# A change to a kernel

A Trainium2 kernel in Tile for eight cores. Each change is traced through the code before it is run; then its result is given, and at the end why.

## The inputs

From the reference program:

~~~python
D_MODEL = 1024
BATCH = 1
SEQ = 256
DEPTH = 2
ATT_HEADS = 8
ATT_HEAD_DIM = 64
ATT_WIDTH = ATT_HEADS * ATT_HEAD_DIM
POOL_GROUPS = 4
POOL_GROUP_DIM = 64
POOL_WIDTH = POOL_GROUPS * POOL_GROUP_DIM
POOL_WINDOWS = (2, 4, 8, 16)
HGRN_HEADS = 4
HGRN_KEY_DIM = 64
HGRN_VAL_DIM = 64
HGRN_WIDTH = HGRN_HEADS * HGRN_KEY_DIM
MIX_WIDTH = ATT_WIDTH + POOL_WIDTH + HGRN_HEADS * HGRN_VAL_DIM
DILATED_GROUPS = ((128, 1), (512, 4), (2048, 16))
NUM_BUCKETS = 32
MAX_DISTANCE = 1024
HGRN_CHUNK = 64
D_FF = 2816
IN_SPLITS = (ATT_WIDTH, ATT_WIDTH, ATT_WIDTH, POOL_WIDTH,
             HGRN_WIDTH, HGRN_HEADS * HGRN_VAL_DIM, HGRN_WIDTH, HGRN_WIDTH,
             HGRN_HEADS * HGRN_VAL_DIM)
IN_COLS = sum(IN_SPLITS)
EPS = 1e-6
NEG = -1e30
kernel_name = "hybrid_dilated_pool_hgrn2_encoder"
_drawn_inputs = setup_float32
def setup_float32(seed: int = 0) -> dict:
    key = jax.random.key(0)
    ks = jax.random.split(key, 20)
    nrm = lambda k, shape, sc: jax.random.normal(k, shape, jnp.float32) * sc
    return {
        "x": nrm(ks[0], (BATCH, SEQ, D_MODEL), 1.0),
        "ffn1_norm": 1.0 + nrm(ks[1], (DEPTH, D_MODEL), 0.1),
        "ffn1_w_gate": nrm(ks[2], (DEPTH, D_MODEL, D_FF), D_MODEL ** -0.5),
        "ffn1_w_up": nrm(ks[3], (DEPTH, D_MODEL, D_FF), D_MODEL ** -0.5),
        "ffn1_w_down": nrm(ks[4], (DEPTH, D_FF, D_MODEL), D_FF ** -0.5),
        "mix_norm": 1.0 + nrm(ks[5], (DEPTH, D_MODEL), 0.1),
        "w_in": nrm(ks[6], (DEPTH, D_MODEL, IN_COLS), D_MODEL ** -0.5),
        "q_norm": 1.0 + nrm(ks[7], (DEPTH, ATT_HEADS, ATT_HEAD_DIM), 0.1),
        "k_norm": 1.0 + nrm(ks[8], (DEPTH, ATT_HEADS, ATT_HEAD_DIM), 0.1),
        "rel_bias": nrm(ks[9], (NUM_BUCKETS, ATT_HEADS), 0.5),
        "pool_w": nrm(ks[10], (DEPTH, POOL_GROUPS, POOL_GROUP_DIM, POOL_GROUP_DIM), POOL_GROUP_DIM ** -0.5),
        "pool_scale": 1.0 + nrm(ks[11], (DEPTH, POOL_WIDTH), 0.1),
        "hgrn_lb_logits": nrm(ks[12], (2, DEPTH, HGRN_WIDTH), 1.0),
        "hgrn_norm": 1.0 + nrm(ks[13], (DEPTH, HGRN_VAL_DIM), 0.1),
        "w_out": nrm(ks[14], (DEPTH, MIX_WIDTH, D_MODEL), MIX_WIDTH ** -0.5),
        "ffn2_norm": 1.0 + nrm(ks[15], (DEPTH, D_MODEL), 0.1),
        "ffn2_w_gate": nrm(ks[16], (DEPTH, D_MODEL, D_FF), D_MODEL ** -0.5),
        "ffn2_w_up": nrm(ks[17], (DEPTH, D_MODEL, D_FF), D_MODEL ** -0.5),
        "ffn2_w_down": nrm(ks[18], (DEPTH, D_FF, D_MODEL), D_FF ** -0.5),
    }
def setup_float32(seed=0):
    import zlib
    import numpy as np
    out = dict(_drawn_inputs(seed))
    spreads = {}
    factors = {'q_norm': 4.349, 'k_norm': 4.621}
    for name, (base, spread) in spreads.items():
        noise = np.random.default_rng([zlib.crc32(name.encode()), seed]).standard_normal(out[name].shape)
        drawn = base * np.exp(spread * noise) if base else spread * noise
        out[name] = __import__('jax').numpy.asarray(drawn.astype(out[name].dtype))
    for name, factor in factors.items():
        out[name] = (out[name] * factor).astype(out[name].dtype)
    return out
def setup_inputs():
    return {k: jnp.asarray(v).astype(jnp.bfloat16) for k, v in setup_float32(0).items()}
~~~

## The kernel

This version passes the check below. Parts that the changes do not touch are left out, as marked.

~~~python
import math
import ml_dtypes
import numpy as np
import concourse.bass as bass
from concourse import mybir
bf = mybir.dt.bfloat16
f32 = mybir.dt.float32
u8 = mybir.dt.uint8
ALU = mybir.AluOpType
AF = mybir.ActivationFunctionType
A3 = ("core_a", "core_b", "hbm")
G8 = [list(range(8))]
EPS = 1e-6
BF = ml_dtypes.bfloat16
EXPT = "natural_log_exp_and_others"
FFT = ((0, 128), (128, 128), (256, 96))
ZMIN = -10.0
CH = 32
SUB = 16
NCH = 256 // CH
def input_shard_spec():
    col = (None, None, A3)
# ... lines 23 to 36 left out
def _tables():
    rel = np.arange(512) - 255
    cnt = (np.abs(rel) <= 64).astype(int) + (rel % 4 == 0) + (rel % 16 == 0)
    oh = np.zeros((34, 512), np.float32)
    oh[_bucket(rel), np.arange(512)] = 1.0
    lc = np.where(cnt > 0, np.log(np.maximum(cnt, 1)), -1e30)
    oh[32] = lc.astype(BF).astype(np.float32)
    oh[33] = np.where(cnt > 0, lc - oh[32], 0.0)
    t = np.arange(256)
    pool = np.zeros((4, 256, 256), np.float32)
    for g, w in enumerate((2, 4, 8, 16)):
        lo = np.clip(t - w // 2, 0, 256)
        hi = np.clip(t + w - w // 2, 0, 256)
        pool[g] = ((t[:, None] >= lo) & (t[:, None] < hi)) / (hi - lo) - np.eye(256)
    i = np.arange(128)
    sub, blk, odd = i // SUB, i // CH, (i // SUB) % 2
    s, c = i[:, None], i[None]
    same = sub[:, None] == sub[None]
    cross = blk[:, None] == blk[None]
    m1f = (same & (s <= c) & (odd[None] == 0)) | (cross & (odd[None] == 1) & (odd[:, None] == 0))
    m1b = (same & (s >= c) & (odd[None] == 1)) | (cross & (odd[None] == 0) & (odd[:, None] == 1))
    m2f = (same & (s <= c))[:, odd == 1]
    m2b = (same & (s >= c))[:, odd == 0]
    msk = np.concatenate([m1f, m1b, m2f, m2b], 1).astype(np.uint8)
    cb = np.zeros((128, 128 + 128 // CH), np.float32)
    cb[:, 0:128] = (i[:, None] // 64 == i[None] // 64) / 64.0
    cb[:, 128:] = i[:, None] // CH == np.arange(128 // CH)[None]
    sg = np.stack([np.where(i < 64, 1.0, -1.0), np.where(i < 64, -1.0, 1.0)], 1).astype(np.float32)
    return oh.astype(BF), pool.reshape(1024, 256).astype(BF), msk, cb.astype(BF), sg
class K:
    def __init__(self, tc, ins, outs):
        self.tc, self.nc, self.ins, self.outs = tc, tc.nc, ins, outs
        self.n = self.xi = 0
        self.pend = []
        self.loads = []
    def tile(self, shape, dt, name):
        return self.cp.tile(shape, dt, name=name)
    def wt(self, shape, dt, tag, bufs=2):
        self.n += 1
        return self.wp.tile(shape, dt, name=f"{tag}_{self.n}", tag=tag, bufs=bufs)
    def bank(self, dt=f32, tag="b"):
        self.n += 1
        return self.ps.tile([128, 512 if dt == f32 else 1024], dt, name=f"{tag}{self.n}", tag=tag, bufs=2 if tag == "d" else 3)
    def dep(self, inst, prev, cls):
        self.tc.add_manual_dep(
            inst.ins, prev.ins.name, mybir.DependencyInfo(cls, mybir.DependencyReason.DATA), reason="order")
    def table(self, name):
        self.nc.scalar.preload_act_table_set(name)
    def load(self, n, gate=None):
        for _ in range(min(n, len(self.loads))):
            out, src = self.loads.pop(0)()
            d = self.nc.sync.dma_start(out=out, in_=src)
            if gate is not None:
                self.dep(d, gate, mybir.DependencyClass.Sync)
    def load_ffn(self, nm, l):
        ins = self.ins
        W = {}
        def alloc():
            W["g"] = self.wt([128, 8, 352], bf, "wg", 3)
            W["u"] = self.wt([128, 8, 352], bf, "wu", 3)
            W["d"] = self.wt([128, 3, 1024], bf, "wd", 3)
        def piece(key, k0):
            def go():
                if not W:
                    alloc()
                if key != "d":
                    src = ins[f"{nm}_w_{'gate' if key == 'g' else 'up'}"][l].rearrange("(k p) f -> p k f", p=128)
                    return W[key][:, k0:k0 + 2, :], src[:, k0:k0 + 2, :]
                w = FFT[k0][1]
                return W["d"][0:w, k0, :], ins[f"{nm}_w_down"][l][128 * k0:128 * k0 + w, :]
            return go
        self.loads += [piece("u", k) for k in (0, 2, 4, 6)] + [piece("g", k) for k in (0, 2, 4, 6)]
        self.loads += [piece("d", k) for k in range(3)]
        return W
    def load_mix(self, l):
        ins, pid, h2 = self.ins, self.pid, self.h2
        m = {}
        wi = m["wi"] = self.tile([128, 8, 512], bf, f"wi{l}")
        wo = m["wo"] = self.tile([128, 1024], bf, f"wo{l}")
        src = ins["w_in"][l].rearrange("(k p) f -> p k f", p=128)
        cols = [(128, 2304 + h2 * 64, 64), (192, 2560 + h2 * 64, 64),
                (320, 1024 + pid * 64, 64), (384, 2048 + pid * 32, 32), (416, 2048 + 32 + h2 * 128 - pid * 32, 32),
                (448, 1536 + pid * 32, 32), (480, 2816 + pid * 32, 32),
                (0, pid * 64, 64), (64, 512 + pid * 64, 64), (256, 1792 + h2 * 64, 64)]
        def piece(o, s, w):
            return lambda: (wi[:, :, o:o + w], src[:, :, bass.ds(s, w)])
        wsrc = ins["w_out"][l]
        self.loads.append(lambda: (wo[64:96, :], wsrc[bass.ds(768 + pid * 32, 32), :]))
        self.loads += [piece(*c) for c in cols]
        self.loads.append(lambda: (wo[0:64, :], wsrc[bass.ds(pid * 64, 64), :]))
        return m
    def consts(self):
        nc = self.nc
        self.table("silu_and_others")
        self.idb = self.tile([128, 128], bf, "idb")
        self.idf = self.tile([128, 128], f32, "idf")
        for t in (self.idb, self.idf):
            nc.gpsimd.memset(t[:], 0.0)
            nc.gpsimd.affine_select(out=t[:], in_=t[:], compare_op=ALU.not_equal, fill=1.0,
                                    base=0, pattern=[[-1, 128]], channel_multiplier=1)
        self.onesb = self.tile([128, 128], bf, "onesb")
        nc.vector.memset(self.onesb[:], 1.0)
        self.onesf = self.tile([128, 128], f32, "onesf")
        nc.vector.memset(self.onesf[:], 1.0)
        self.mhalf = self.tile([128, 1], f32, "mhalf")
        nc.vector.memset(self.mhalf[:], -0.5)
        self.o1024 = self.tile([128, 1], bf, "o1024")
        nc.vector.memset(self.o1024[:], 1.0 / 1024)
    def load_x(self):
        nc, ins, q = self.nc, self.ins, self.nc.sync
        x = ins["x"][0].rearrange("(a p) d -> p a d", p=128)
        self.xt = self.wt([128, 2, 1024], bf, "Dx", 1)
        self.gx = self.wt([128, 1024], bf, "S", 1)
        self.xo = self.tile([128, 2, 128], bf, "xo")
        q.dma_start(out=self.xt[:, 0, :], in_=x[:, 0, :])
        q.dma_start(out=self.gx[:], in_=ins["ffn1_norm"][0:1, :].to_broadcast([128, 1024]))
    def load_own(self):
        nc, ins, q = self.nc, self.ins, self.nc.sync
        x = ins["x"][0].rearrange("(a p) d -> p a d", p=128)
        q.dma_start(out=self.xt[:, 1, :], in_=x[:, 1, :])
        q.dma_start(out=self.xo[:], in_=x[:, :, bass.ds(self.pid * 128, 128)])
        self.gnb = self.tile([128, 6], bf, "gn")
        for i, nm in enumerate(("ffn1_norm", "mix_norm", "ffn2_norm")):
            q.dma_start(out=self.gnb[:, 2 * i:2 * i + 2],
                        in_=ins[nm].rearrange("l d -> d l")[bass.ds(self.pid * 128, 128), :])
    def x_src(self, a):
        nc = self.nc
        ss = self.wt([128, 1], f32, "ss")
        sq = self.wt([128, 1024], bf, "xsq", 1)
        nc.scalar.activation(sq[:], self.xt[:, a, :], AF.Square, scale=1.0 / 32, accum_out=ss[:])
        xg = self.wt([128, 1024], bf, "xg")
        nc.vector.tensor_tensor(out=xg[:], in0=self.xt[:, a, :], in1=self.gx[:], op=ALU.mult)
        nc.vector.tensor_scalar(out=ss[:], in0=ss[:], scalar1=EPS, scalar2=None, op0=ALU.add)
        st = self.stat_pre(ss)
        p = self.bank(bf)
        for k in range(8):
            nc.tensor.transpose(p[:, k * 128:k * 128 + 128], xg[:, k * 128:k * 128 + 128], self.idb[:])
        hT = self.wt([128, 1024], bf, "hT")
        nc.vector.tensor_copy(hT[:, 0:512], p[:, 0:512])
        nc.scalar.copy(hT[:, 512:1024], p[:, 512:1024])
        return (lambda k: hT[:, k * 128:k * 128 + 128]), st
    def own(self):
        nc = self.nc
        self.h = [None, None]
        self.gn = self.tile([128, 6], f32, "gnf")
        nc.vector.tensor_copy(self.gn[:], self.gnb[:])
        for a in range(2):
            po = self.bank(bf, "d")
            nc.tensor.transpose(po[:, 0:128], self.xo[:, a, :], self.idb[:])
            self.h[a] = self.wt([128, 128], f32, "h", 6)
            nc.vector.tensor_copy(self.h[a][:], po[:, 0:128])
    def load_consts(self):
        nc, ins, pid, h2, q = self.nc, self.ins, self.pid, self.h2, self.nc.sync
        oh, pool, msk, cb, sg = _tables()
        ohd = nc.inline_tensor(oh, name="ohtab")
        poold = nc.inline_tensor(pool, name="pooltab")
        mskd = nc.inline_tensor(msk, name="msktab")
        cbd = nc.inline_tensor(cb, name="cbtab")
        sgd = nc.inline_tensor(sg, name="sgtab")
        self.oh = self.wt([34, 512], bf, "o2", 1)
        self.rb = self.tile([32, 1], bf, "rb")
        self.msk = self.tile([128, 384], u8, "msk")
        self.cb = self.tile([128, 128 + 128 // CH], bf, "cb")
        self.bo, self.bmask = self.cb[:, 0:128], self.cb[:, 128:]
        self.sg = self.tile([128, 2], f32, "sg")
        self.pm = self.tile([128, 2, 256], bf, "pm")
        self.lg = self.tile([128, 2], bf, "lg")
        q.dma_start(out=self.oh[:], in_=ohd[:])
        q.dma_start(out=self.rb[:], in_=ins["rel_bias"][:, bass.ds(pid, 1)])
        q.dma_start(out=self.msk[:], in_=mskd[:])
        q.dma_start(out=self.cb[:], in_=cbd[:])
        q.dma_start(out=self.sg[:], in_=sgd[:])
        q.dma_start(out=self.pm[:], in_=poold[bass.ds(h2 * 256, 256), :].rearrange("(a p) t -> p a t", p=128))
        for d in range(2):
            q.dma_start(out=self.lg[64 * d:64 * d + 64, :],
                        in_=ins["hgrn_lb_logits"][d].rearrange("l c -> c l")[bass.ds(h2 * 64, 64), :])
    def load_small(self, l, m):
        ins, pid, h2, q = self.ins, self.pid, self.h2, self.nc.sync
        gb = m["gb"] = self.tile([128, 2], bf, f"gqk_b{l}")
        q.dma_start(out=gb[0:64, 0:1], in_=ins["q_norm"][l].rearrange("h d -> d h")[:, bass.ds(pid, 1)])
        q.dma_start(out=gb[64:128, 0:1], in_=ins["k_norm"][l].rearrange("h d -> d h")[:, bass.ds(pid, 1)])
        q.dma_start(out=gb[64:96, 1:2], in_=ins["hgrn_norm"][l].rearrange("(d o) -> d o", o=1)[bass.ds(pid % 2 * 32, 32), :])
        pw = m["pw"] = self.tile([32, 64], bf, f"pw{l}")
        q.dma_start(out=pw[:], in_=ins["pool_w"][l].rearrange("g c d -> (g c) d")[bass.ds(pid * 32, 32), :])
        psc = m["psc"] = self.tile([64, 1], bf, f"psc{l}")
        q.dma_start(out=psc[:], in_=ins["pool_scale"][l].rearrange("(d o) -> d o", o=1)[bass.ds(h2 * 64, 64), :])
        wop = m["wop"] = self.wt([64, 1024], bf, "wop", 1)
        q.dma_start(out=wop[:], in_=ins["w_out"][l][bass.ds(512 + h2 * 64, 64), :])
    def small_mix(self, m):
        nc = self.nc
        gb = m["gb"]
        g = m["gqk"] = self.wt([128, 2], f32, "gqk", 2)
        nc.vector.tensor_scalar(out=g[0:64, 0:1], in0=gb[0:64, 0:1], scalar1=0.125, scalar2=None, op0=ALU.mult)
        nc.vector.tensor_copy(g[64:128, 0:1], gb[64:128, 0:1])
        nc.vector.tensor_copy(g[64:96, 1:2], gb[64:96, 1:2])
        wo = m["wo"]
        nc.gpsimd.tensor_scalar(out=wo[64:96, :], in0=wo[64:96, :], scalar1=g[64:96, 1:2], scalar2=None, op0=ALU.mult)
        pscf = self.wt([64, 1], f32, "pscf")
        nc.vector.tensor_copy(pscf[:], m["psc"][:])
        pt = self.bank(bf, "d")
        nc.tensor.transpose(pt[0:64, 0:32], m["pw"][:], self.idb[0:32, 0:32])
        pwT = self.wt([64, 32], bf, "pwT")
        nc.vector.tensor_scalar(out=pwT[:], in0=pt[0:64, 0:32], scalar1=pscf[:], scalar2=None, op0=ALU.mult)
        for hh in range(2):
            pp = self.bank(tag="d")
            nc.tensor.matmul(pp[96:128, :], pwT[:], m["wop"][:, hh * 512:hh * 512 + 512], start=True, stop=True)
            nc.scalar.copy(m["wo"][96:128, hh * 512:hh * 512 + 512], pp[96:128, :])
    def bias_table(self):
        nc = self.nc
        tb = self.tile([34, 128], bf, "tb")
        nc.gpsimd.memset(tb[:], 1.0)
        rbf = self.tile([32, 1], f32, "rbf")
        nc.vector.tensor_copy(rbf[:], self.rb[:])
        nc.vector.tensor_scalar(out=tb[0:32, :], in0=tb[0:32, :], scalar1=rbf[:], scalar2=None, op0=ALU.mult)
        pb = self.bank(tag="d")
        nc.tensor.matmul(pb[:], tb[:], self.oh[:], start=True, stop=True)
        vb = self.wt([128, 512], f32, "xg", 2)
        nc.scalar.copy(vb[:], pb[:])
        dr = nc.dram_tensor("bias_scratch", [128 * 512], f32)
        nc.sync.dma_start(out=dr[:].rearrange("(p f) -> p f", p=128), in_=vb[:])
        self.T = self.tile([128, 384], f32, "Tbias")
        nc.sync.dma_start(out=self.T[:], in_=bass.AP(dr, 127, [[511, 128], [1, 384]]))
    def lower_bounds(self):
        nc = self.nc
        df = self.tile([128, 1], f32, "lbd")
        nc.vector.tensor_tensor(out=df[:], in0=self.lg[:, 0:1], in1=self.lg[:, 1:2], op=ALU.subtract)
        nc.vector.tensor_scalar(out=df[:], in0=df[:], scalar1=60.0, scalar2=None, op0=ALU.min)
        ex = self.tile([128, 1], f32, "lbe")
        nc.scalar.activation(ex[:], df[:], AF.Exp)
        nc.vector.tensor_scalar(out=ex[:], in0=ex[:], scalar1=1.0, scalar2=None, op0=ALU.add)
        lb1 = self.tile([128, 1], f32, "lb1")
        nc.vector.reciprocal(lb1[:], ex[:])
        om1 = self.tile([128, 1], f32, "om1")
        nc.vector.tensor_scalar(out=om1[:], in0=lb1[:], scalar1=-1.0, scalar2=1.0, op0=ALU.mult, op1=ALU.add)
        no1 = self.tile([128, 1], f32, "no1")
        nc.vector.tensor_scalar(out=no1[:], in0=om1[:], scalar1=-1.0, scalar2=None, op0=ALU.mult)
        self.lb = (lb1, om1, no1)
    def zero_tiles(self):
        nc = self.nc
        z = self.zt = {}
        self.ones = self.tile([128, 128], bf, "ones_scan")
        nc.gpsimd.memset(self.ones[:], 1.0)
        for nm, shp, dt in (("C", [128, 257], f32), ("qhf", [128, 256], bf), ("qhb", [128, 256], bf),
                            ("q2f", [128, 128], bf), ("q2b", [128, 128], bf), ("afb", [128, 2, 352], bf),
                            ("kh", [128, 256], bf), ("Ds", [128, NCH], f32), ("dE", [128, NCH, 3], f32)):
            z[nm] = self.tile(shp, dt, "z" + nm)
            nc.gpsimd.memset(z[nm][:], 0.0)
        z["vblk"] = self.tile([128, 2, 64, NCH // 2], bf, "zvblk")
    def stat_pre(self, ms, mix=False):
        nc = self.nc
        r = self.wt([128, 1], f32, "rcol", 4)
        nc.gpsimd.tensor_tensor(out=r[:], in0=ms[:], in1=self.mhalf[:], op=ALU.pow)
        dv = None
        if mix:
            dv = self.wt([128, 128], bf, "dv", 4)
            nc.vector.tensor_scalar(out=dv[:], in0=self.idf[:], scalar1=ms[:], scalar2=EPS, op0=ALU.mult, op1=ALU.mult)
        dg = self.wt([128, 128], f32, "diag")
        nc.vector.tensor_scalar(out=dg[:], in0=self.idf[:], scalar1=r[:], scalar2=None, op0=ALU.mult)
        return r, dg, dv
    def stat_mm(self, st):
        nc = self.nc
        p = self.bank(tag="d")
        self.g_stat = nc.tensor.matmul(p[:, 0:128], self.onesf[:], st[1][:], start=True, stop=True)
        R = self.wt([128, 128], f32, "R", 4)
        nc.scalar.copy(R[:], p[:, 0:128])
        return R
    def ss_of(self, ev):
        nc = self.nc
        ss = self.wt([128, 1], f32, "ss")
        self.g_ss = nc.vector.tensor_reduce(out=ss[:], in_=ev[:, :, ev.shape[2] - 1], axis=mybir.AxisListType.X, op=ALU.add)
        return ss
    def bv(self, ev):
        return ev[:, :, 0:64].bitcast(bf)
    def a2a(self, part):
        i = self.xi
        self.xi += 1
        rv = self.abuf.pop(0)
        self.cc.remote_dma_broadcast_einops(rv[:], part[:], remote_sem=self.cc.sems[i], rearrange="R p S f -> S p R f")
        self.cc.wait_inc(self.cc.sems[i], 16, acquire=[rv[:]])
        return rv
    def bcast(self, pay):
        i = self.xi
        self.xi += 1
        rv = self.bbuf.pop(0)
        self.cc.remote_dma_broadcast_einops(rv[:], pay[:], remote_sem=self.cc.sems[i], repeat="R p f -> S p R f")
        self.cc.wait_inc(self.cc.sems[i], 16, acquire=[rv[:]])
        return rv
    def out_proj(self, lhs, rhs, nk, mid=None):
        nc = self.nc
        part = self.wt([128, 8, 128], bf, "part", 3)
        for j0, j1, eng in ((0, 3, "a"), (3, 6, "v"), (6, 8, "a")):
            p = self.bank(tag="m")
            for j in range(j0, j1):
                for t in range(nk):
                    nc.tensor.matmul(p[:, (j - j0) * 128:(j - j0) * 128 + 128], lhs(t, j), rhs(t), start=(t == 0), stop=(t == nk - 1))
            dst = part[:, j0:j1, :].rearrange("p j f -> p (j f)")
            (nc.scalar.copy if eng == "a" else nc.vector.tensor_copy)(dst, p[:, 0:(j1 - j0) * 128])
            if j0 == 0 and mid:
                mid()
        return self.a2a(part)
    def red_mm(self, rv):
        p = self.bank(tag="d")
        for r in range(8):
            self.g_red = self.nc.tensor.matmul(p[:, 0:128], self.idb[:], rv[:, r, :], start=(r == 0), stop=(r == 7))
        return p
    def red_ev(self, a, p, coef, gi):
        nc = self.nc
        if gi is None:
            pay = self.wt([128, 128], bf, "payf", 2)
            nc.vector.scalar_tensor_tensor(out=pay[:], in0=p[:, 0:128], scalar=coef, in1=self.h[a][:], op0=ALU.mult, op1=ALU.add)
            return lambda: self.bcast(pay)
        hn = self.wt([128, 128], f32, "h", 6)
        nc.vector.scalar_tensor_tensor(out=hn[:], in0=p[:, 0:128], scalar=coef, in1=self.h[a][:], op0=ALU.mult, op1=ALU.add)
        self.h[a] = hn
        lo = gi in (2, 3)
        n = 129 if lo else 65
        pt = self.wt([128, n], f32, f"pay{n}", 2)
        pay = pt[:, 0:64].bitcast(bf)
# ... lines 355 to 360 left out
        def send():
            nc.tensor.matmul(p[:, 256:257], sq[:], self.o1024[:], start=True, stop=True)
            nc.vector.tensor_scalar(out=pt[:, n - 1:n], in0=p[:, 256:257], scalar1=EPS / 8, scalar2=None, op0=ALU.add)
            return self.bcast(pt)
        return send
    def fill(self, n):
        p = self.bank(tag="d")
        for _ in range(n):
            self.nc.tensor.matmul(p[:], self.idb[:], self.warm[:], start=True, stop=True)
    def flush_mm(self):
        rv, coef, gi, out = self.pend
        self.pend = (self.red_mm(rv), coef, gi, out)
    def flush_ev(self):
        p, coef, gi, out = self.pend
        self.pend = None
# ... lines 376 to 378 left out
        return go
    def gu_mm(self, hT, W, t, mid=None):
        nc = self.nc
        o, w = FFT[t]
        p = self.bank()
        for k in range(8):
            nc.tensor.matmul(p[0:w, 128:256], W["u"][:, k, o:o + w], hT(k), start=(k == 0), stop=(k == 7))
        if mid:
            mid()
        for k in range(8):
            nc.tensor.matmul(p[0:w, 0:128], W["g"][:, k, o:o + w], hT(k), start=(k == 0), stop=(k == 7))
        return p
    def gu_ev(self, p, R, t):
        nc = self.nc
        w = FFT[t][1]
        g = self.wt([128, 128], f32, "g", 3)
        nc.vector.tensor_tensor(out=g[0:w, :], in0=p[0:w, 0:128], in1=R[0:w, :], op=ALU.mult)
        s = self.wt([128, 128], bf, "s", 3)
        nc.scalar.activation(s[0:w, :], g[0:w, :], AF.Silu)
        u = self.wt([128, 128], bf, "u", 3)
        nc.vector.tensor_tensor(out=u[0:w, :], in0=p[0:w, 128:256], in1=R[0:w, :], op=ALU.mult)
        return s, u, w
    def gu_mul(self, e, at, t):
        s, u, w = e
        return self.nc.vector.tensor_tensor(out=at[0:w, t, :], in0=s[0:w, :], in1=u[0:w, :], op=ALU.mult)
    def dn(self, W, at, mid):
        return self.out_proj(lambda t, j: W["d"][0:FFT[t][1], t, j * 128:j * 128 + 128],
                             lambda t: at[0:FFT[t][1], t, :], 3, mid)
    def half_in(self, ev):
        if callable(ev):
            return ev()
        st = self.stat_pre(self.ss_of(ev))
        self.load(4, self.g_ss)
        E = self.bv(ev)
        return (lambda k: E[:, k, :]), st
    def ffn(self, ev, W, gi, both, table=None, hook=None):
        nxt = [None, None]
        at = [self.wt([128, 3, 128], bf, "at", 4) for _ in range(2)]
        def rest(a, hT, st, p0):
            R = []
            p1 = self.gu_mm(hT, W, 1, lambda: R.append(self.stat_mm(st)))
            e0 = self.gu_ev(p0, R[0], 0)
            p2 = self.gu_mm(hT, W, 2)
            e1 = self.gu_ev(p1, R[0], 1)
            self.gu_mul(e0, at[a], 0)
            e2 = self.gu_ev(p2, R[0], 2)
            self.gu_mul(e1, at[a], 1)
            return e2
        hT, st = self.half_in(ev[0])
        p0 = self.gu_mm(hT, W, 0)
        in1 = ev[1]() if callable(ev[1]) else None
        e2 = rest(0, hT, st, p0)
        if both:
            hT, st = in1 or self.half_in(ev[1])
            p0 = self.gu_mm(hT, W, 0)
            self.gu_mul(e2, at[0], 2)
            rv0 = self.dn(W, at[0], None)
        else:
            self.flush_mm()
            self.gu_mul(e2, at[0], 2)
            send = self.flush_ev()
            rv0 = self.dn(W, at[0], send)
            hT, st = self.half_in(ev[1])
            p0 = self.gu_mm(hT, W, 0)
        if hook:
            hook()
        e2 = rest(1, hT, st, p0)
        p = self.red_mm(rv0)
        self.gu_mul(e2, at[1], 2)
        send0 = self.red_ev(0, p, 0.5, gi)
        def mid():
            nxt[0] = send0()
        rv1 = self.dn(W, at[1], mid)
        if table:
            self.table(table)
        self.pend = (rv1, 0.5, gi, nxt)
        return nxt
    def mixer(self, l, ev, m, gi):
        nc, z = self.nc, self.zt
        wi, wo = m["wi"], m["wo"]
        g = m["gqk"]
        lb1, om1, no1 = self.lb if l else (None, None, None)
        sg, ns = (self.sg[:, 1:2], self.sg[:, 0:1]) if l == 0 else (self.sg[:, 0:1], self.sg[:, 1:2])
        es = -1.0 if l == 0 else 1.0
        H = NCH // 2
        T2, TK, X1 = [self.bank(tag="m") for _ in range(3)]
        T1, T3 = X1[:, 0:256], X1[:, 256:512]
        f = lambda nm, rows=128, dt=f32, cols=256: self.wt([rows, cols], dt, nm, 1)
        V = self.wt([128, 2, 192], bf, "V", 1)
        zf, e, s, Gt, kk = f("zf"), f("e"), f("sgm"), f("G"), f("kk")
# ... lines 469 to 471 left out
        Y = self.wt([128, 2, 128], bf, "Y", 1)
# ... lines 473 to 476 left out
        E = self.wt([128, NCH, 3], f32, "E", 1)
        sub4 = lambda t: t.rearrange("p (j u t) -> p j u t", u=2, t=SUB)
        st, R, dv, P = [None] * 2, [None] * 2, [None] * 2, [None] * 2
        nc.gpsimd.memset(dE[0:64, H - 1, 0:2], 0.0)
        def sl(a):
            return slice(a * 128, a * 128 + 128)
# ... lines 483 to 519 left out
        def decay(a):
            c = sl(a)
            nc.vector.tensor_tensor_scan(out=C[:, a * 128 + 1:a * 128 + 129], data0=self.ones[:], data1=Gt[:, c],
                                         initial=(C[:, 128:129] if a else 0.0), op0=ALU.mult, op1=ALU.add)
            j0, j1 = a * H, a * H + H
            f0, f1 = (0, H - 1) if a == 0 else (H - 1, NCH - 1)
            b0, b1 = (1, H) if a == 0 else (H, NCH)
            for q, o in ((slice(0, 64), 1), (slice(64, 128), 0)):
                nc.vector.tensor_tensor(out=x[q, c].rearrange("p (j t) -> p j t", t=SUB),
                                        in0=C[q, a * 128 + o:a * 128 + o + 128].rearrange("p (j t) -> p j t", t=SUB),
                                        in1=ref[q, 2 * j0:2 * j1].unsqueeze(2).to_broadcast([64, 2 * H, SUB]), op=ALU.subtract)
            q = slice(0, 64)
            nc.vector.tensor_tensor(out=dE[q, f0:f1, 0:2], in0=ref2[q, f0 + 1:f1 + 1, 0:1].to_broadcast([64, f1 - f0, 2]),
                                    in1=ref2[q, f0:f1, :], op=ALU.subtract)
            q = slice(64, 128)
            nc.vector.tensor_tensor(out=dE[q, b0:b1, 0:2], in0=ref2[q, b0:b1, :],
                                    in1=ref2[q, b0 - 1:b1 - 1, 1:2].to_broadcast([64, b1 - b0, 2]), op=ALU.subtract)
            nc.vector.tensor_tensor(out=dE[:, j0:j1, 2:3], in0=ref2[:, j0:j1, 1:2], in1=ref2[:, j0:j1, 0:1], op=ALU.subtract)
            nc.scalar.activation(Ek[:, c], x[:, c], AF.Exp, scale=ns)
            e0 = 0 if a == 0 else H - 1
            nc.scalar.activation(E[:, e0:j1, :], dE[:, e0:j1, :], AF.Exp, scale=es)
        def keys(a):
            c = sl(a)
            nc.vector.tensor_tensor(out=kt[:, c], in0=kk[:, c], in1=Ek[:, c], op=ALU.mult)
            f0, f1 = (0, H - 1) if a == 0 else (H - 1, NCH - 1)
            b0, b1 = (1, H) if a == 0 else (H, NCH)
            for q, u0, u1 in ((slice(0, 64), f0, f1), (slice(64, 128), b0, b1)):
                nc.vector.tensor_tensor(out=sub4(kh[:])[q, u0:u1], in0=sub4(kt[:])[q, u0:u1],
                                        in1=E[q, u0:u1, 0:2].unsqueeze(3).to_broadcast([64, u1 - u0, 2, SUB]), op=ALU.mult)
        def queries(a):
            c = sl(a)
            j0, j1 = a * H, a * H + H
            for q in (slice(0, 64), slice(64, 128)):
                nc.scalar.copy(hq[q, c], T3[0:64, c])
            nc.scalar.activation(Eq[:, c], x[:, c], AF.Exp, scale=sg)
            for nm, q, u in (("f", slice(0, 64), 1), ("b", slice(64, 128), 0)):
                q2 = z["q2" + nm][q, a * 64:a * 64 + 64].rearrange("p (j t) -> p j t", t=SUB)
                nc.gpsimd.tensor_tensor(out=q2, in0=sub4(hq[:])[q, j0:j1, u, :], in1=sub4(Eq[:])[q, j0:j1, u, :], op=ALU.mult)
                qh = sub4(z["qh" + nm][:])
                nc.vector.tensor_tensor(out=qh[q, j0:j1, 1 - u, :], in0=sub4(hq[:])[q, j0:j1, 1 - u, :],
                                        in1=sub4(Eq[:])[q, j0:j1, 1 - u, :], op=ALU.mult)
                nc.gpsimd.tensor_tensor(out=qh[q, j0:j1, u, :], in0=q2, in1=E[q, j0:j1, 2:3].to_broadcast([64, H, SUB]), op=ALU.mult)
        def intra(a):
            c = sl(a)
            pa = self.bank()
            for i, nm in enumerate("fb"):
                nc.tensor.matmul(pa[:, 128 * i:128 * i + 128], kt[:, c], z["qh" + nm][:, c], start=True, stop=True)
            for i, nm in enumerate("fb"):
                nc.tensor.matmul(pa[:, 256 + 64 * i:320 + 64 * i], kt[:, c], z["q2" + nm][:, a * 64:a * 64 + 64], start=True, stop=True)
            nc.vector.copy_predicated(z["afb"][:, a, :].rearrange("p (d w) -> p d w", d=2)[:, :, 0:128],
                                      self.msk[:, 0:256].rearrange("p (d w) -> p d w", d=2),
                                      pa[:, 0:256].rearrange("p (d w) -> p d w", d=2))
            o = z["afb"][:, a, 16:336].rearrange("p (d j t) -> p d j t", d=2, t=CH)[:, :, 0:H, 0:SUB]
            nc.vector.copy_predicated(o, self.msk[:, 256:384].rearrange("p (d j t) -> p d j t", d=2, t=SUB),
                                      pa[:, 256:384].rearrange("p (d j t) -> p d j t", d=2, t=SUB))
        def vblock(a):
            nc.gpsimd.tensor_tensor(out=z["vblk"][:, a, :, :], in0=V[:, a, 64:128].unsqueeze(2).to_broadcast([128, 64, H]),
                                    in1=self.bmask.unsqueeze(1).to_broadcast([128, 64, H]), op=ALU.mult)
        def gate():
            zc = self.wt([128, 2, 32], f32, "zc", 1)
            nc.gpsimd.tensor_scalar(out=zc[:], in0=V[:, :, 160:192], scalar1=-40.0, scalar2=None, op0=ALU.max)
            nc.scalar.activation(zc[:], zc[:], AF.Exp, scale=-1.0)
            nc.scalar.activation(zc[:], zc[:], AF.Ln, bias=1.0)
            nc.scalar.activation(zc[:], zc[:], AF.Exp, scale=-1.0)
            nc.gpsimd.tensor_tensor(out=gz[:], in0=zc[:], in1=V[:, :, 160:192], op=ALU.mult)
        def qk_stat(a):
            c = sl(a)
            pn = self.bank()
            nc.tensor.matmul(pn[:, 0:128], self.bo, sqk[:, c], start=True, stop=False)
            nc.tensor.matmul(pn[:, 0:128], self.onesb[:], dv[a][:], start=False, stop=True)
            nc.scalar.activation(rs[:, c], pn[:, 0:128], AF.Ln)
            nc.scalar.activation(rs[:, c], rs[:, c], AF.Exp, scale=-0.5)
        def qk(a):
            c = sl(a)
            nc.vector.scalar_tensor_tensor(out=kT[:, c], in0=T1[64:128, c], scalar=g[64:128, 0:1], in1=rs[64:128, c],
                                           op0=ALU.mult, op1=ALU.mult)
            nc.vector.scalar_tensor_tensor(out=qT[:, c], in0=T1[0:64, c], scalar=g[0:64, 0:1], in1=rs[0:64, c],
                                           op0=ALU.mult, op1=ALU.mult)
        def scores(a):
            c = sl(a)
            pS = self.bank()
            nc.tensor.matmul(pS[:, 0:256], qT[:, c], kT[:], start=True, stop=True)
            return pS
        def softmax(a, pS):
            sc = self.wt([128, 256], f32, "sc")
            mx = self.wt([128, 1], f32, "mx")
            nc.vector.tensor_tensor_reduce(out=sc[:], in0=pS[:, 0:256], in1=self.T[:, 128 - 128 * a:384 - 128 * a], scale=1.0,
                                           scalar=-3e38, op0=ALU.add, op1=ALU.max, accum_out=mx[:])
            nm = self.wt([128, 1], f32, "nm")
            nc.vector.tensor_scalar(out=nm[:], in0=mx[:], scalar1=-1.0, scalar2=None, op0=ALU.mult)
            P = self.wt([128, 256], bf, "P")
            ls = self.wt([128, 1], f32, "ls")
            nc.scalar.activation(P[:], sc[:], AF.Exp, bias=nm[:], accum_out=ls[:])
            return P, ls
        def probs(P):
            pP = self.bank(bf)
            for b in range(2):
                nc.tensor.transpose(pP[:, b * 128:b * 128 + 128], P[:, b * 128:b * 128 + 128], self.idb[:])
            PT = self.wt([128, 256], bf, "PT")
            nc.vector.tensor_copy(PT[:], pP[:, 0:256])
            return PT
        def attend(a, PT, ls, O):
            for b in range(2):
                nc.tensor.matmul(O[:, 128 + 64 * a:192 + 64 * a], PT[:, b * 128:b * 128 + 128], V[:, b, 0:64], start=(b == 0), stop=(b == 1))
            il = self.wt([128, 1], f32, "il")
            nc.vector.reciprocal(il[:], ls[:])
            nc.vector.tensor_scalar(out=Y[:, a, 0:64], in0=O[:, 128 + 64 * a:192 + 64 * a], scalar1=il[:], scalar2=None, op0=ALU.mult)
        proj(0)
        decay(0)
        vblock(0)
        keys(0)
        proj(1)
        self.load(16, self.g_stat)
        queries(0)
        qk_stat(0)
        qk(0)
        decay(1)
        vblock(1)
        keys(1)
        qk_stat(1)
        pt = self.bank(bf)
        for a in range(2):
            nc.tensor.transpose(pt[:, a * 128:a * 128 + 128], kh[:, sl(a)], self.idb[:])
        khT = self.wt([128, 2, 128], bf, "khT", 1)
        nc.scalar.copy(khT[:], pt[:, 0:256].rearrange("p (a c) -> p a c", a=2))
        Ds = z["Ds"]
        Dx = self.wt([128, 64, NCH], f32, "Dx", 1)
        nc.gpsimd.tensor_copy(Ds[0:64, 1:NCH - 1], E[0:64, 1:NCH - 1, 0])
        nc.gpsimd.tensor_copy(Ds[64:128, 1:NCH - 1], E[64:128, NCH - 2:0:-1, 1])
        nc.gpsimd.tensor_copy(Dx[:], Ds[:].unsqueeze(1).to_broadcast([128, 64, NCH]))
        dS = self.bank(tag="d")
        dS3 = dS[:].rearrange("p (v j) -> p v j", j=NCH)
        for a in range(2):
            nc.tensor.matmul(dS3[0:64, :, a * H:a * H + H], khT[:, a, 0:64], z["vblk"][:, a, :, :], start=True, stop=True)
            nc.tensor.matmul(dS3[64:128, :, H - a * H:2 * H - a * H], khT[:, a, 64:128], z["vblk"][:, a, :, ::-1], start=True, stop=True)
        qk(1)
        queries(1)
        intra(0)
        gate()
        if l == 0:
            self.lower_bounds()
        pS = [scores(a) for a in range(2)]
        S = self.wt([128, 64, NCH], bf, "S", 1)
        nc.vector.tensor_tensor_scan(out=S[:].rearrange("p v j -> p (v j)"), data0=Dx[:].rearrange("p v j -> p (v j)"),
                                     data1=dS[:], initial=0.0, op0=ALU.mult, op1=ALU.add)
        intra(1)
        sm = [softmax(a, pS[a]) for a in range(2)]
        O = self.bank(tag="m")
        for a in range(2):
            o = O[:, 64 * a:64 * a + 64]
            nc.tensor.matmul(o, z["afb"][:, a, 0:128], V[:, a, 64:128], start=True, stop=False)
            for jj in range(H):
                j = a * H + jj
# ... lines 673 to 676 left out
                if j < NCH - 1:
                    nc.tensor.matmul(o[q], z["qhb"][:, cj], S[:, :, NCH - 2 - j], start=False, stop=False)
            nc.tensor.matmul(o, z["afb"][:, a, 176:304], V[:, a, 64:128], start=False, stop=True)
        ssq = self.wt([128, 2], f32, "ssq", 1)
        osq = self.wt([128, 64], bf, "osq", 2)
        rs2 = self.wt([128, 2], f32, "rs2", 1)
        for a in range(2):
            nc.scalar.activation(osq[:], O[:, 64 * a:64 * a + 64], AF.Square, scale=0.125, accum_out=ssq[:, a:a + 1])
        nc.gpsimd.tensor_tensor(out=ssq[:], in0=ssq[:], in1=em[:], op=ALU.add)
        nc.gpsimd.tensor_tensor(out=rs2[:], in0=ssq[:], in1=self.mhalf[:].to_broadcast([128, 2]), op=ALU.pow)
        PT = [probs(sm[a][0]) for a in range(2)]
        pU = self.bank()
        for a in range(2):
            for b in range(2):
                nc.tensor.matmul(pU[:, 32 * a:32 * a + 32], self.pm[:, b, sl(a)], V[:, b, 128:160], start=(b == 0), stop=(b == 1))
        nc.scalar.copy(Y[:, :, 96:128], pU[:, 0:64].rearrange("p (a c) -> p a c", a=2))
        rv = []
        for a in range(2):
            attend(a, PT[a], sm[a][1], O)
            nc.vector.scalar_tensor_tensor(out=Y[:, a, 64:96], in0=O[:, 64 * a:64 * a + 32], scalar=rs2[:, a:a + 1],
                                           in1=gz[:, a, :], op0=ALU.mult, op1=ALU.mult)
            pY = self.bank(bf)
            nc.tensor.transpose(pY[:, 0:128], Y[:, a, :], self.idb[:])
            yT = self.wt([128, 128], bf, "yT")
            nc.vector.tensor_copy(yT[:], pY[:, 0:128])
            rv.append(self.out_proj(lambda t, j: wo[:, j * 128:j * 128 + 128], lambda t: yT[:], 1))
        nxt = []
        for a in range(2):
            p = self.red_mm(rv[a])
            nxt.append(self.red_ev(a, p, 1.0, gi)())
        self.table("silu_and_others")
        return nxt
    def final(self, ev):
        nc = self.nc
        out = self.outs[0][0].rearrange("(a p) d -> p a d", p=128)
        for a in range(2):
            if a:
                self.flush_mm()
                self.flush_ev()()
            p = self.bank(bf)
            for k in range(8):
                nc.tensor.transpose(p[:, k * 128:k * 128 + 128], ev[a][:, k, :], self.idb[:])
            o = self.wt([128, 1024], bf, "hT")
            nc.vector.tensor_copy(o[:, 0:512], p[:, 0:512])
            nc.scalar.copy(o[:, 512:1024], p[:, 512:1024])
            nc.sync.dma_start(out=out[:, a, :], in_=o[:])
def kernel(tc, ins, outs):
    k = K(tc, ins, outs)
    nc = tc.nc
    k.pid = nc.partition_id()
    k.h2 = k.pid // 2
    with tc.sbuf_pool(name="cp", bufs=1) as k.cp, tc.sbuf_pool(name="wp", bufs=2) as k.wp, \
            tc.psum_pool(name="ps", bufs=3) as k.ps:
        k.abuf = [k.tile([128, 8, 128], bf, f"ra{i}") for i in range(12)]
        k.bbuf = [k.tile([128, 8, 129 if i in (0, 1, 6, 7) else 65], f32, f"rb{i}") if i < 10 else
                  k.tile([128, 8, 128], bf, f"rb{i}") for i in range(12)]
        with tc.collective(replica_groups=G8, shared_outs=[b[:] for b in k.abuf + k.bbuf], sems=24) as k.cc, \
                tc.manual_schedule():
            k.load_x()
            k.consts()
            W = {("1", 0): k.load_ffn("ffn1", 0)}
            k.load(8)
            k.load_own()
            k.load(3)
            M = [k.load_mix(0)]
            k.load_consts()
            k.load_small(0, M[0])
            k.load(6)
            hT = k.x_src(0)
            def second():
                return k.x_src(1)
            def hook0():
                k.load(6, k.g_stat)
                W["2", 0] = k.load_ffn("ffn2", 0)
                W["1", 1] = k.load_ffn("ffn1", 1)
                M.append(k.load_mix(1))
                W["2", 1] = k.load_ffn("ffn2", 1)
                k.load(4, k.g_stat)
                k.own()
                k.zero_tiles()
                k.bias_table()
                k.small_mix(M[0])
            ev = k.ffn([lambda: hT, second], W["1", 0], 2, True, EXPT, hook0)
            ev = k.mixer(0, ev, M[0], 4)
            k.load_small(1, M[1])
            ev = k.ffn(ev, W["2", 0], 1, True)
            def small1():
                k.small_mix(M[1])
            ev = k.ffn(ev, W["1", 1], 3, False, EXPT, small1)
            ev = k.mixer(1, ev, M[1], 5)
            ev = k.ffn(ev, W["2", 1], None, True)
            k.final(ev)
~~~

## The check

Each version is built for the chip and then run in the instruction-level simulator with its race detector on. The run must end, and the outputs must be finite and agree with the reference within bounds. A version can fail by a data race, a semaphore race, a deadlock, NaN or inf, wrong values, a read of memory that it has not written, or a refusal by the build. The simulator fills memory that was never written with NaN and refuses most reads of bytes that still belong to an earlier tile. Tile gives a tile its slot at its first write; tiles of one tag take their slots in the order in which the code first writes them, while other ready work may be reordered; a deadlock over slots is found when the kernel is built.

## Change 1, to the kernel above

~~~diff
--- before.py
+++ after.py
@@ -138,6 +138,10 @@
         nc.vector.memset(self.onesb[:], 1.0)
         self.onesf = self.tile([128, 128], f32, "onesf")
         nc.vector.memset(self.onesf[:], 1.0)
+        self.warm = self.tile([128, 512], bf, "warm")
+        nc.vector.memset(self.warm[:], 0.0)
+        self.tb = self.tile([34, 128], bf, "tb")
+        nc.vector.memset(self.tb[:], 1.0)
         self.mhalf = self.tile([128, 1], f32, "mhalf")
         nc.vector.memset(self.mhalf[:], -0.5)
         self.o1024 = self.tile([128, 1], bf, "o1024")
@@ -168,13 +172,14 @@
         nc.vector.tensor_tensor(out=xg[:], in0=self.xt[:, a, :], in1=self.gx[:], op=ALU.mult)
         nc.vector.tensor_scalar(out=ss[:], in0=ss[:], scalar1=EPS, scalar2=None, op0=ALU.add)
         st = self.stat_pre(ss)
-        p = self.bank(bf)
-        for k in range(8):
-            nc.tensor.transpose(p[:, k * 128:k * 128 + 128], xg[:, k * 128:k * 128 + 128], self.idb[:])
         hT = self.wt([128, 1024], bf, "hT")
-        nc.vector.tensor_copy(hT[:, 0:512], p[:, 0:512])
-        nc.scalar.copy(hT[:, 512:1024], p[:, 512:1024])
-        return (lambda k: hT[:, k * 128:k * 128 + 128]), st
+        def turn():
+            p = self.bank(bf, "m")
+            for k in range(8):
+                nc.tensor.transpose(p[:, k * 128:k * 128 + 128], xg[:, k * 128:k * 128 + 128], self.idb[:])
+            nc.vector.tensor_copy(hT[:, 0:512], p[:, 0:512])
+            nc.scalar.copy(hT[:, 512:1024], p[:, 512:1024])
+        return (lambda k: hT[:, k * 128:k * 128 + 128]), st, turn
     def own(self):
         nc = self.nc
         self.h = [None, None]
@@ -186,7 +191,7 @@
             self.h[a] = self.wt([128, 128], f32, "h", 6)
             nc.vector.tensor_copy(self.h[a][:], po[:, 0:128])
     def load_consts(self):
-        nc, ins, pid, h2, q = self.nc, self.ins, self.pid, self.h2, self.nc.sync
+        nc, ins, pid, h2, q = self.nc, self.ins, self.pid, self.h2, self.nc.gpsimd
         oh, pool, msk, cb, sg = _tables()
         ohd = nc.inline_tensor(oh, name="ohtab")
         poold = nc.inline_tensor(pool, name="pooltab")
@@ -211,7 +216,7 @@
             q.dma_start(out=self.lg[64 * d:64 * d + 64, :],
                         in_=ins["hgrn_lb_logits"][d].rearrange("l c -> c l")[bass.ds(h2 * 64, 64), :])
     def load_small(self, l, m):
-        ins, pid, h2, q = self.ins, self.pid, self.h2, self.nc.sync
+        ins, pid, h2, q = self.ins, self.pid, self.h2, self.nc.gpsimd
         gb = m["gb"] = self.tile([128, 2], bf, f"gqk_b{l}")
         q.dma_start(out=gb[0:64, 0:1], in_=ins["q_norm"][l].rearrange("h d -> d h")[:, bass.ds(pid, 1)])
         q.dma_start(out=gb[64:128, 0:1], in_=ins["k_norm"][l].rearrange("h d -> d h")[:, bass.ds(pid, 1)])
@@ -230,7 +235,7 @@
         nc.vector.tensor_copy(g[64:128, 0:1], gb[64:128, 0:1])
         nc.vector.tensor_copy(g[64:96, 1:2], gb[64:96, 1:2])
         wo = m["wo"]
-        nc.gpsimd.tensor_scalar(out=wo[64:96, :], in0=wo[64:96, :], scalar1=g[64:96, 1:2], scalar2=None, op0=ALU.mult)
+        nc.vector.tensor_scalar(out=wo[64:96, :], in0=wo[64:96, :], scalar1=g[64:96, 1:2], scalar2=None, op0=ALU.mult)
         pscf = self.wt([64, 1], f32, "pscf")
         nc.vector.tensor_copy(pscf[:], m["psc"][:])
         pt = self.bank(bf, "d")
@@ -243,8 +248,7 @@
             nc.scalar.copy(m["wo"][96:128, hh * 512:hh * 512 + 512], pp[96:128, :])
     def bias_table(self):
         nc = self.nc
-        tb = self.tile([34, 128], bf, "tb")
-        nc.gpsimd.memset(tb[:], 1.0)
+        tb = self.tb
         rbf = self.tile([32, 1], f32, "rbf")
         nc.vector.tensor_copy(rbf[:], self.rb[:])
         nc.vector.tensor_scalar(out=tb[0:32, :], in0=tb[0:32, :], scalar1=rbf[:], scalar2=None, op0=ALU.mult)
@@ -366,7 +370,7 @@
     def fill(self, n):
         p = self.bank(tag="d")
         for _ in range(n):
-            self.nc.tensor.matmul(p[:], self.idb[:], self.warm[:], start=True, stop=True)
+            self.nc.tensor.matmul(p[:], self.warm[:, 0:128], self.warm[:], start=True, stop=True)
     def flush_mm(self):
         rv, coef, gi, out = self.pend
         self.pend = (self.red_mm(rv), coef, gi, out)
@@ -414,22 +418,24 @@
     def ffn(self, ev, W, gi, both, table=None, hook=None):
         nxt = [None, None]
         at = [self.wt([128, 3, 128], bf, "at", 4) for _ in range(2)]
-        def rest(a, hT, st, p0):
+        def rest(a, hT, st, p0, turn=None):
             R = []
             p1 = self.gu_mm(hT, W, 1, lambda: R.append(self.stat_mm(st)))
             e0 = self.gu_ev(p0, R[0], 0)
+            if turn:
+                turn()
             p2 = self.gu_mm(hT, W, 2)
             e1 = self.gu_ev(p1, R[0], 1)
             self.gu_mul(e0, at[a], 0)
             e2 = self.gu_ev(p2, R[0], 2)
             self.gu_mul(e1, at[a], 1)
             return e2
-        hT, st = self.half_in(ev[0])
+        hT, st = self.half_in(ev[0])[0:2]
         p0 = self.gu_mm(hT, W, 0)
         in1 = ev[1]() if callable(ev[1]) else None
-        e2 = rest(0, hT, st, p0)
+        e2 = rest(0, hT, st, p0, in1 and in1[2])
         if both:
-            hT, st = in1 or self.half_in(ev[1])
+            hT, st = in1[0:2] if in1 else self.half_in(ev[1])
             p0 = self.gu_mm(hT, W, 0)
             self.gu_mul(e2, at[0], 2)
             rv0 = self.dn(W, at[0], None)
@@ -440,8 +446,6 @@
             rv0 = self.dn(W, at[0], send)
             hT, st = self.half_in(ev[1])
             p0 = self.gu_mm(hT, W, 0)
-        if hook:
-            hook()
         e2 = rest(1, hT, st, p0)
         p = self.red_mm(rv0)
         self.gu_mul(e2, at[1], 2)
@@ -449,6 +453,8 @@
         def mid():
             nxt[0] = send0()
         rv1 = self.dn(W, at[1], mid)
+        if hook:
+            hook()
         if table:
             self.table(table)
         self.pend = (rv1, 0.5, gi, nxt)
@@ -546,12 +552,13 @@
             for q, u0, u1 in ((slice(0, 64), f0, f1), (slice(64, 128), b0, b1)):
                 nc.vector.tensor_tensor(out=sub4(kh[:])[q, u0:u1], in0=sub4(kt[:])[q, u0:u1],
                                         in1=E[q, u0:u1, 0:2].unsqueeze(3).to_broadcast([64, u1 - u0, 2, SUB]), op=ALU.mult)
-        def queries(a):
+        def q_exp(a):
             c = sl(a)
-            j0, j1 = a * H, a * H + H
             for q in (slice(0, 64), slice(64, 128)):
                 nc.scalar.copy(hq[q, c], T3[0:64, c])
             nc.scalar.activation(Eq[:, c], x[:, c], AF.Exp, scale=sg)
+        def queries(a):
+            j0, j1 = a * H, a * H + H
             for nm, q, u in (("f", slice(0, 64), 1), ("b", slice(64, 128), 0)):
                 q2 = z["q2" + nm][q, a * 64:a * 64 + 64].rearrange("p (j t) -> p j t", t=SUB)
                 nc.gpsimd.tensor_tensor(out=q2, in0=sub4(hq[:])[q, j0:j1, u, :], in1=sub4(Eq[:])[q, j0:j1, u, :], op=ALU.mult)
@@ -627,15 +634,17 @@
         proj(0)
         decay(0)
         vblock(0)
+        q_exp(0)
+        qk_stat(0)
         keys(0)
+        self.fill(6)
         proj(1)
         self.load(16, self.g_stat)
-        queries(0)
-        qk_stat(0)
-        qk(0)
         decay(1)
         vblock(1)
+        qk(0)
         keys(1)
+        self.fill(8)
         qk_stat(1)
         pt = self.bank(bf)
         for a in range(2):
@@ -647,23 +656,26 @@
         nc.gpsimd.tensor_copy(Ds[0:64, 1:NCH - 1], E[0:64, 1:NCH - 1, 0])
         nc.gpsimd.tensor_copy(Ds[64:128, 1:NCH - 1], E[64:128, NCH - 2:0:-1, 1])
         nc.gpsimd.tensor_copy(Dx[:], Ds[:].unsqueeze(1).to_broadcast([128, 64, NCH]))
+        qk(1)
         dS = self.bank(tag="d")
         dS3 = dS[:].rearrange("p (v j) -> p v j", j=NCH)
         for a in range(2):
             nc.tensor.matmul(dS3[0:64, :, a * H:a * H + H], khT[:, a, 0:64], z["vblk"][:, a, :, :], start=True, stop=True)
             nc.tensor.matmul(dS3[64:128, :, H - a * H:2 * H - a * H], khT[:, a, 64:128], z["vblk"][:, a, :, ::-1], start=True, stop=True)
-        qk(1)
-        queries(1)
-        intra(0)
-        gate()
-        if l == 0:
-            self.lower_bounds()
+        q_exp(1)
+        queries(0)
         pS = [scores(a) for a in range(2)]
         S = self.wt([128, 64, NCH], bf, "S", 1)
         nc.vector.tensor_tensor_scan(out=S[:].rearrange("p v j -> p (v j)"), data0=Dx[:].rearrange("p v j -> p (v j)"),
                                      data1=dS[:], initial=0.0, op0=ALU.mult, op1=ALU.add)
+        queries(1)
+        intra(0)
+        self.fill(4)
+        sm = [softmax(a, pS[a]) for a in range(2)]
         intra(1)
-        sm = [softmax(a, pS[a]) for a in range(2)]
+        gate()
+        if l == 0:
+            self.lower_bounds()
         O = self.bank(tag="m")
         for a in range(2):
             o = O[:, 64 * a:64 * a + 64]
@@ -690,16 +702,19 @@
             for b in range(2):
                 nc.tensor.matmul(pU[:, 32 * a:32 * a + 32], self.pm[:, b, sl(a)], V[:, b, 128:160], start=(b == 0), stop=(b == 1))
         nc.scalar.copy(Y[:, :, 96:128], pU[:, 0:64].rearrange("p (a c) -> p a c", a=2))
-        rv = []
         for a in range(2):
             attend(a, PT[a], sm[a][1], O)
+        for a in range(2):
             nc.vector.scalar_tensor_tensor(out=Y[:, a, 64:96], in0=O[:, 64 * a:64 * a + 32], scalar=rs2[:, a:a + 1],
                                            in1=gz[:, a, :], op0=ALU.mult, op1=ALU.mult)
+        self.fill(6)
+        yT = []
+        for a in range(2):
             pY = self.bank(bf)
             nc.tensor.transpose(pY[:, 0:128], Y[:, a, :], self.idb[:])
-            yT = self.wt([128, 128], bf, "yT")
-            nc.vector.tensor_copy(yT[:], pY[:, 0:128])
-            rv.append(self.out_proj(lambda t, j: wo[:, j * 128:j * 128 + 128], lambda t: yT[:], 1))
+            yT.append(self.wt([128, 128], bf, "yT"))
+            nc.vector.tensor_copy(yT[a][:], pY[:, 0:128])
+        rv = [self.out_proj(lambda t, j: wo[:, j * 128:j * 128 + 128], lambda t: yT[a][:], 1) for a in range(2)]
         nxt = []
         for a in range(2):
             p = self.red_mm(rv[a])
@@ -739,29 +754,32 @@
             k.load_own()
             k.load(3)
             M = [k.load_mix(0)]
-            k.load_consts()
-            k.load_small(0, M[0])
-            k.load(6)
-            hT = k.x_src(0)
+            k.load(7)
+            k.fill(6)
+            first = k.x_src(0)
+            first[2]()
+            k.fill(2)
             def second():
-                return k.x_src(1)
-            def hook0():
-                k.load(6, k.g_stat)
-                W["2", 0] = k.load_ffn("ffn2", 0)
-                W["1", 1] = k.load_ffn("ffn1", 1)
-                M.append(k.load_mix(1))
-                W["2", 1] = k.load_ffn("ffn2", 1)
-                k.load(4, k.g_stat)
+                r = k.x_src(1)
+                k.load_consts()
+                k.load_small(0, M[0])
+                k.zero_tiles()
                 k.own()
-                k.zero_tiles()
+                return r
+            def small0():
                 k.bias_table()
                 k.small_mix(M[0])
-            ev = k.ffn([lambda: hT, second], W["1", 0], 2, True, EXPT, hook0)
+                k.load(5, k.g_red)
+            def small1():
+                k.small_mix(M[1])
+            W["2", 0] = k.load_ffn("ffn2", 0)
+            W["1", 1] = k.load_ffn("ffn1", 1)
+            M.append(k.load_mix(1))
+            W["2", 1] = k.load_ffn("ffn2", 1)
+            ev = k.ffn([lambda: first, second], W["1", 0], 2, True, EXPT, small0)
             ev = k.mixer(0, ev, M[0], 4)
             k.load_small(1, M[1])
             ev = k.ffn(ev, W["2", 0], 1, True)
-            def small1():
-                k.small_mix(M[1])
             ev = k.ffn(ev, W["1", 1], 3, False, EXPT, small1)
             ev = k.mixer(1, ev, M[1], 5)
             ev = k.ffn(ev, W["2", 1], None, True)
~~~

### Trace

**Step 1. The hunks in order.**
- `consts`: `self.warm` [128,512] bf16 and `self.tb` [34,128] bf16, both written by VectorE memset.
- `x_src`: the transposes and evacuations move into `turn()`, PSUM tag "m"; a triple is returned.
- `load_consts`, `load_small`: the DMA queue becomes gpsimd.
- `small_mix`: the scaling of `wo[64:96]` moves to VectorE.
- `bias_table`: uses `self.tb`.
- `fill`: the stationary operand becomes `self.warm[:, 0:128]`.
- `ffn`: `turn` runs inside `rest`; slices `[0:2]`; `hook` runs after the second `dn`.
- `mixer`: `queries` is split into `q_exp` and `queries`; blocks are reordered; fills on tag "d"; the tail is split into loops.
- `kernel`: all later weights are queued before the first `ffn`; `load(7)` replaces `load(6)`; `hook0` with `load(6)` and `load(4)` goes; `small0` has `load(5, k.g_red)`.

**Step 2. New constants and fills.** `self.warm` is memset in `consts`, which runs before `k.fill(6)`. The matmul takes a [128,128] stationary and a [128,512] moving operand, both bf16 in SBUF, and writes 512 fp32 columns, one bank, with `start=True`. Nobody reads the result. Tags b, m and d take 3, 3 and 2 banks, eight in all. `self.tb` is written before `bias_table` scales it. Both are legal and written before use.

**Step 3. The deferred transposes.** Is `hT` read before `turn` writes it? For half 0, `first[2]()` runs in `kernel` before `ffn`. For half 1, `rest(0, ..., in1 and in1[2])` calls it before `gu_mm` for half 1. `half_in(ev[0])[0:2]` works on a triple and on a pair, and `in1[0:2] if in1` unpacks two. Tag "m" is free then, since `dn` comes later. `xg` has two slots and `vb`, its third user, is written only in the hook. The suspicion closes at `turn()`.

**Step 4. Moved constants.** `second()` issues `load_consts`, `load_small`, `zero_tiles` and `own`. `self.h` is set there, before `red_ev(0, ...)`. `self.oh`, `self.rb`, `m["gb"]`, `m["pw"]` and `m["wop"]` have their DMAs issued before the hook reads them, and Tile orders those reads. The DMAs neither transpose nor touch PSUM. `small_mix` on VectorE uses an fp32 `[P,1]` scalar at partition 64 beside data at partition 64, so both start in one quadrant.

**Step 5. Mixer order.** `q_exp(0)` reads `T3[0:64, c]` and `x`; `decay(0)` writes `x`, and T3 for half 0 must come from `proj(0)`, the only call before it that can write it. `queries(0)` needs `hq`, `Eq` and `E`, all set earlier. `qk(1)` follows `qk_stat(1)`, and both `scores` follow both `qk`. `pS` holds two "b" banks, `intra(0)` takes the third, and `softmax` frees `pS` before `intra(1)`. `dS` is read by the scan before `fill(4)` asks for a "d" slot. The list comprehension calls `lambda t: yT[a][:]` inside the same trip, so it binds the right `a`; "yT" has two slots for two tiles. No fault appears in the printed order. `proj` is left out, so whether `sqk` and `dv[0]` are ready for the earlier `qk_stat(0)` is not shown.

**Step 6. Does `self.loads` still deliver each weight in time?** `load` pops the first `n` entries, so the trips can be counted.

The passing order: 11 entries for ffn1 layer 0, popped by 8 + 3. `load_mix(0)` adds 12; `load(6)` and `load(6, g_stat)` pop 12. The hook queues ffn2/0 (11), ffn1/1 (11), mix1 (12) and ffn2/1 (11), 45 in all, and `load(4, g_stat)` leaves 41. Mixer 0's `load(16)` leaves 25. Each later `ffn` calls `half_in` twice with `load(4)`: 17, then 9. At mixer 1 only 9 of the 11 ffn2/1 entries remain, so all of mix1 is issued.

After the change: `load(7)` pops 7 of mix0's 12, leaving 5; the 45 are queued behind, 50 in all. The first `ffn` has callable halves, and `half_in` returns at `return ev()` without a load. `small0` pops 5, exactly the rest of mix0, leaving 45. The old `load(4)` has no successor. Mixer 0's `load(16)` leaves 29: ffn2/0 is complete, and 5 of ffn1/1 are issued.

**Step 7. The later trips.** `ffn` on ffn2/0 pops 8: the last 6 of ffn1/1 and 2 of mix1, leaving 21. So ffn1/1 is whole before its use. `ffn` on ffn1/1 pops 8 more, making 10 of mix1's 12 and leaving 13. `small_mix(M[1])` pops nothing and needs only `wo[64:96]`, the first mix1 entry, which is issued.

The two mix1 entries still queued are the eleventh and twelfth: the column piece `(256, 1792 + h2 * 64, 64)` and `wo[0:64, :]`. Mixer 1 begins `proj(0)`, `decay(0)`, `vblock(0)`, `q_exp(0)`, and so on, with `self.load(16, self.g_stat)` only after `proj(1)`.

**Step 8. Who reads `wi1[:, :, 256:320]`?** Column 1792 is where the HGRN query block starts: 3 × 512 + 256. Its product is what `queries` took from `T3`. `q_exp(0)` reads `T3[0:64, 0:128]` before that load, so the product must already have been computed, and its weights read, in `proj(0)`. The tile `wi1` is a `cp` tile written only by these pieces; 64 columns of every k block would have no writer before the read. The DMA issued later would wait behind that read and cannot supply it. The Trainium skill does not say anything that would supply these bytes. `wo[0:64]` is read only in `out_proj`, after the load, so that one closes.

**Step 9. What could rescue it?** Only a load inside the unseen lines of `proj` (or `flush_ev`). The passing count needs none: with the printed loads, every piece arrives in time. The printed loads of the new version fall four short of the old position at mixer 1, and two of those four are mix1 pieces.

**Step 10. Weighing.** Steps 2 to 5 leave no fault in the printed code. Step 8 gives a read of unwritten SBUF in mixer 1, on every schedule, since the write is issued after the read in program order. The NaN fill would follow from the same read, but the read itself is met first. No slot deadlock or semaphore fault was found ahead of it. The forecast is a read of never-written memory in the second layer's `proj(0)`, with the unseen lines of `proj` as the remaining doubt.

Verdict before the run: it reads memory that it has not written, or goes out of bounds (chance of passing: 10 in 100).

### Result

The version read memory that it had not written, or went out of bounds.

~~~text
concourse.bass_interp.WorkerFailure: Worker process crashed during simulation: 1 (exit code 1), 2 (exit code 1), 3 (exit code 1), 4 (exit code 1), 5 (exit code 1), 6 (exit code 1), 7 (exit code 1), 8 (exit code 1)
Worker 1 raised RuntimeError: Attempt to read data for sbuf tensor wi1_228 (id: 53) accessed memory that's uninitialized
(The other workers' errors are in this exception's `raised`, and on stderr.)
~~~

## Trying a fix

Steps 7 and 8 found this: `wi1_228` is the layer-1 `wi1`, read with columns 256:320 unissued. A repair must pop four more entries before mixer 1; `small0`, where `k.load(5, k.g_red)` stands, is nearest the dropped `load(4, k.g_stat)` and restores every later count.

~~~diff
--- before.py
+++ after.py
@@ -770,5 +770,5 @@
                 k.bias_table()
                 k.small_mix(M[0])
-                k.load(5, k.g_red)
+                k.load(9, k.g_red)
             def small1():
                 k.small_mix(M[1])
~~~

Nine pops leave 41 entries, then 25, 17 and 9, the passing version's counts: all twelve mix1 pieces are issued before mixer 1. The four extra entries are `ffn2` layer 0 up pieces, whose tiles take the second of three slots. Both dependencies point at an earlier matmul, so no cycle is added. The remaining risk is a fault in the reordered mixer or tail that the stop in layer 1 hid; mixer 0 ran the same code. Chance of passing: 88 in 100.

The patched version passed the check.

The run confirms that four more pops at `small0` suffice; the patched version was not run on a chip. It cures the fault and keeps the change's reordering. It issues four `ffn2` pieces earlier, behind `k.g_red`, and so moves each later load call four entries further along the list. By the printed counts, a `k.load(4)` between the queuing of the 45 entries and `mixer(1, ...)` would also mend it (not run). "Must pop four more entries" is too strong: one more pop would issue `wi1[:, :, 256:320]` before mixer 1, and the `load(16)` there would issue `wo[0:64, :]` before `out_proj`. Four is what restores the passing version's counts. "Both dependencies" is wrong: nine DMAs each wait on the one `k.g_red`.

## Why change 1 failed

The rule that decides the case comes from the code and the message: a dependency cannot hold a read for a write that comes later in program order, so a weight's load has to be issued before its first reader. Before the change, `hook0` protected these lines with `k.load(4, k.g_stat)`, which kept the shared list ahead of mixer 1. The result would be wrong on a chip too (not run), since these weights arrive after their use.

The trace in hindsight. Steps 6 to 8 decided it by counting list entries, and their counts hold. Step 8's claim of which columns `proj(0)` reads rests on `proj`, which is left out; the message confirms the tile but not the columns. The result settles step 9's doubt: no unseen load rescued mix1. Its "only" was too narrow, since the left-out lines of `red_ev` and the other left-out lines of `mixer` could also have held a load. Step 5 left open whether `sqk` and `dv[0]` are ready for the earlier `qk_stat(0)`; the failing run stopped before its outputs were compared, but the patched version keeps that order and passed the simulator.

To carry over. When a change moves or drops calls that pop a shared list of pending loads, recount the entries issued up to each first reader of a weight, through the last layer, since a shortfall early in the list may surface only at a later tile.
